# A change to a kernel

A Trainium2 kernel in raw Bass for eight cores. Each change is traced through the code before it is run; then its result is given, and at the end why.

## The inputs

From the reference program:

~~~python
D_MODEL = 4096
BATCH = 2
SEQ = 4096
DEPTH = 1
CHUNK = 64
Q_BLOCK = 128
D_MIX = D_MODEL
D_CONV = D_MIX // 2
CONV_WIDTH = 3
N_HEADS = 16
V_HEAD_DIM = 128
D_ATTN = N_HEADS * V_HEAD_DIM
QK_NOPE_DIM = 128
ROPE_DIM = 64
QK_HEAD_DIM = QK_NOPE_DIM + ROPE_DIM
Q_LORA = 1024
KV_LORA = 512
ROPE_THETA = 10000.0
NORM_EPS = 1e-6
ATTN_SCALE = QK_HEAD_DIM ** -0.5
PROJ_SIZES = (D_CONV, D_CONV, D_CONV, D_CONV, Q_LORA, KV_LORA, ROPE_DIM, D_ATTN)
D_IN_PROJ = sum(PROJ_SIZES)
PROJ_SPLITS = tuple(int(v) for v in np.cumsum(PROJ_SIZES)[:-1])
kernel_name = "hymba_shortconv_mla_hybrid_block"
def setup_inputs(seed: int = 0) -> dict:
    key = jax.random.key(seed)
    ks = jax.random.split(key, 12)
    nrm = jax.random.normal
    return {
        "x": nrm(ks[0], (BATCH, SEQ, D_MODEL), jnp.float32),
        "g_in": 1.0 + 0.02 * nrm(ks[1], (DEPTH, D_MODEL), jnp.float32),
        "w_in": nrm(ks[2], (DEPTH, D_MODEL, D_IN_PROJ), jnp.float32) * D_MODEL ** -0.5,
        "conv_w": nrm(ks[3], (DEPTH, CONV_WIDTH, D_CONV), jnp.float32) * CONV_WIDTH ** -0.5,
        "q_norm_g": 1.0 + 0.02 * nrm(ks[4], (DEPTH, Q_LORA), jnp.float32),
        "w_uq": nrm(ks[5], (DEPTH, Q_LORA, N_HEADS * QK_HEAD_DIM), jnp.float32) * Q_LORA ** -0.5,
        "kv_norm_g": 1.0 + 0.02 * nrm(ks[6], (DEPTH, KV_LORA), jnp.float32),
        "w_ukv": nrm(ks[7], (DEPTH, KV_LORA, N_HEADS * (QK_NOPE_DIM + V_HEAD_DIM)), jnp.float32) * KV_LORA ** -0.5,
        "w_out": nrm(ks[8], (DEPTH, D_MIX, D_MODEL), jnp.float32) * D_MIX ** -0.5,
        "g_final": 1.0 + 0.02 * nrm(ks[9], (D_MODEL,), jnp.float32),
    }
~~~

## The kernel

This version passes the check below. Parts that the changes do not touch are left out, as marked.

~~~python
import contextlib
import numpy as np
import concourse.bass as bass
import concourse.mybir as mybir
from concourse.bass_utils import run_bass_kernel_spmd
F32 = mybir.dt.float32
BF16 = mybir.dt.bfloat16
AF = mybir.ActivationFunctionType
ALU = mybir.AluOpType
AX = mybir.AxisListType
NCORES = 8
D = 4096
S = 4096
NMT = 93
EPS = 1e-6
ATTN_SCALE = 192 ** -0.5
CHUNK = 64
NPIECE = 16
HALO = 2
PIECE = CHUNK + HALO
XW = NPIECE * PIECE
GRP = 192
class Tr:
    __slots__ = ("lastw", "readers", "sem", "cnt", "name")
    def __init__(self, name="", over=()):
        self.lastw = None
        self.readers = {}
        self.sem = None
        self.cnt = 0
        self.name = name
        for o in over:
            for ev in ([o.lastw] if o.lastw is not None else []) + list(o.readers.values()):
                self.note(ev)
    def note(self, ev):
        key = ev[1].eng if ev[0] == "c" else id(ev[1])
        old = self.readers.get(key)
        if old is None or (ev[1].pos >= old[1].pos if ev[0] == "c" else ev[2] >= old[2]):
            self.readers[key] = ev
class Ins:
    __slots__ = ("eng", "fn", "deps", "signal", "ordinal", "dma_tr", "dma_val", "pos")
    def __init__(self, eng, fn, deps, pos):
        self.eng = eng
        self.fn = fn
        self.deps = deps
        self.signal = False
        self.ordinal = 0
        self.dma_tr = None
        self.dma_val = 0
        self.pos = pos
ENGS = ("pe", "act", "dve", "pool", "sp")
class Prog:
    def __init__(self):
        self.ins = {e: [] for e in ENGS}
        self.last = {e: None for e in ENGS}
        self.dma_trs = []
        self.sync_same_engine = True
    def _deps(self, eng, reads, writes):
        deps = []
# ... lines 59 to 75 left out
        return out
    def add(self, eng, fn, reads=(), writes=()):
        ins = Ins(eng, fn, self._deps(eng, reads, writes), len(self.ins[eng]))
        ev = ("c", ins)
        for t in reads:
            t.note(ev)
        for t in writes:
            t.lastw = ev
            t.readers = {}
        self.ins[eng].append(ins)
        self.last[eng] = ins
        return ins
    def dma(self, eng, fn, reads=(), writes=(), sem_tr=None):
        ins = Ins(eng, fn, self._deps(eng, reads, writes), len(self.ins[eng]))
        if sem_tr is None:
# ... lines 91 to 94 left out
        ins.dma_tr = sem_tr
        ins.dma_val = sem_tr.cnt
# ... lines 97 to 104 left out
    def join(self, trs):
        evs = [t.lastw for t in trs if t.lastw is not None]
        for ev in evs:
            if ev[0] == "c":
                ev[1].signal = True
        for e in ENGS:
            self.ins[e].append(Ins(e, None, list(evs), len(self.ins[e])))
    def drain_sp(self):
        evs = []
        for e in ("pe", "act", "dve", "pool"):
            if self.last[e] is not None:
                self.last[e].signal = True
                evs.append(("c", self.last[e]))
        for t in self.dma_trs:
            evs.append(("d", t, t.cnt))
        self.ins["sp"].append(Ins("sp", None, list(evs), len(self.ins["sp"])))
    def emit(self, nc, stack):
        esem = {e: stack.enter_context(nc.semaphore("sem_" + e)) for e in ("pe", "act", "dve", "pool")}
        for i, t in enumerate(self.dma_trs):
            t.sem = stack.enter_context(nc.semaphore("dsem%d" % i))
# ... lines 125 to 131 left out
        def run(ename, eng):
            waited = {}
            for i in self.ins[ename]:
                need = {}
                for d in i.deps:
                    if d[0] == "c":
                        sem, val, key = esem[d[1].eng], d[1].ordinal, d[1].eng
                    else:
                        sem, val, key = d[1].sem, d[2], id(d[1])
                    if waited.get(key, 0) >= val:
                        continue
                    if key not in need or need[key][1] < val:
# ... lines 144 to 155 left out
        def _(e):
            run("pe", e)
        @block.scalar
        def _(e):
            run("act", e)
        @block.vector
        def _(e):
            run("dve", e)
        @block.gpsimd
        def _(e):
            run("pool", e)
        @block.sync
        def _(e):
            run("sp", e)
A_CONST = 0
A_YZ = 2048
A_CQG = A_YZ + 32768
A_RQ = A_CQG + 16384
A_B = A_RQ + 8192
ARENA = 212800
def build_program(dbg=False):
    nc = bass.Bass("TRN2", target_bir_lowering=False)
    P = Prog()
    def din(name, shape):
        return nc.dram_tensor(name, list(shape), F32, kind="ExternalInput").ap()
# ... lines 181 to 196 left out
    out = nc.dram_tensor("out", [1024, D], F32, kind="ExternalOutput").ap()
    yc_d = nc.dram_tensor("yc_spill", [8, 128, 16, 128], BF16, kind="Internal").ap()
    stack = contextlib.ExitStack()
    with stack:
        arena = stack.enter_context(nc.sbuf_tensor("arena", [128, ARENA // 4], F32))
        psall = stack.enter_context(nc.psum_tensor("psall", [128, 4096], F32))
        psb = [psall[:, 512 * i:512 * (i + 1)] for i in range(8)]
        tps = [Tr("ps%d" % i) for i in range(8)]
        def v32(off, n):
            assert off % 4 == 0 and off + 4 * n <= ARENA, (off, n)
            return arena[:, off // 4: off // 4 + n]
        def v16(off, n):
            assert off % 4 == 0 and off + 2 * n <= ARENA, (off, n)
            return arena[:, off // 4: off // 4 + n // 2].bitcast(BF16)
        class Bump:
            def __init__(self, off, end):
                self.off, self.end = off, end
            def take(self, nbytes):
                o = self.off
                self.off += (nbytes + 3) // 4 * 4
                assert self.off <= self.end, (self.off, self.end)
                return o
            def f32(self, n):
                return v32(self.take(4 * n), n)
            def b16(self, n):
                return v16(self.take(2 * n), n)
        cb = Bump(A_CONST, A_YZ)
# ... lines 224 to 232 left out
        dmat = cb.f32(128)
        ones_bf = cb.b16(128)
        t_const = Tr("const")
        t_gin = Tr("gin")
# ... lines 237 to 242 left out
        def act_tables():
            P.add("act", lambda e: e.preload_act_table_set("natural_log_exp_and_others"))
        def silu_table():
            P.add("act", lambda e: e.preload_act_table(AF.Silu))
        def mm(out_, lhsT, rhs, start, stop, reads, writes):
            P.add("pe", lambda e: e.matmul(out_, lhsT, rhs, start=start, stop=stop), reads=reads, writes=writes)
        def act(out_, in_, func, reads, writes, scale=1.0, bias=0.0, accum=None):
            if accum is None:
                P.add("act", lambda e: e.activation(out=out_, in_=in_, func=func, scale=scale, bias=bias),
                      reads=reads, writes=writes)
            else:
                P.add("act", lambda e: e.activation(out=out_, in_=in_, func=func, scale=scale, bias=bias, accum_out=accum),
                      reads=reads, writes=writes)
        def tt(out_, a, b, op, reads, writes, eng="dve"):
            P.add(eng, lambda e: e.tensor_tensor(out=out_, in0=a, in1=b, op=op), reads=reads, writes=writes)
        def ts(out_, a, s, op, reads, writes, eng="dve"):
            P.add(eng, lambda e: e.tensor_scalar(out=out_, in0=a, scalar1=s, scalar2=None, op0=op), reads=reads, writes=writes)
        def stt(out_, a, s, b, op0, op1, reads, writes):
            P.add("dve", lambda e: e.scalar_tensor_tensor(out=out_, in0=a, scalar=s, in1=b, op0=op0, op1=op1),
                  reads=reads, writes=writes)
        def rsqrt(out_, in_, scale, reads, writes):
            act(out_, in_, AF.Ln, reads + [t_eps], writes, scale=scale, bias=eps_ap)
            act(out_, out_, AF.Exp, writes, writes, scale=-0.5)
        YZ = v16(A_YZ, 16384).rearrange("p (f t) -> p f t", f=16)
        t_yz = [[Tr() for _ in range(2)] for _ in range(16)]
        CQG = v16(A_CQG, 8192).rearrange("p (k t) -> p k t", k=8)
        t_cqg = [[Tr() for _ in range(2)] for _ in range(8)]
        rqb = [v32(A_RQ + b * 2048, 512) for b in range(2)]
        csq = [v32(A_RQ + 4096 + b * 2048, 512) for b in range(2)]
        t_rqb = [Tr(), Tr()]
        t_csq = [Tr(), Tr()]
        bb = Bump(A_B, ARENA)
        o_xg = bb.take(32 * XW * 2)
        XG = v16(o_xg, 32 * XW).rearrange("p (k t) -> p k t", k=32)
        t_xg = [Tr() for _ in range(32)]
        o_ws = bb.take(5 * 8192)
        WS = [v16(o_ws + b * 8192, 4096).rearrange("p (k c) -> p k c", k=32) for b in range(5)]
        t_ws = [Tr("ws%d" % b) for b in range(5)]
        o_cko = bb.take(8192 + 2048)
        CKO = v16(o_cko, 4096).rearrange("p (k t) -> p k t", k=4)
# ... lines 283 to 296 left out
        def pieces(ap):
            return ap.rearrange("p (n c) -> p n c", c=PIECE)
        def own(ap, bi):
            return pieces(ap)[:, 8 * bi:8 * bi + 8, HALO:PIECE]
        def q64(ap):
            return ap.rearrange("p (n c) -> p n c", c=CHUNK)
        rb_own = [own(rb, b) for b in range(2)]
        nw = [0]
        def wload(m, after=()):
            i = nw[0] % 5
            nw[0] += 1
            P.dma("pool", lambda e: e.dma_start(out=WS[i], in_=w_in_t[m], max_dma_last_dim=8192), reads=after,
                  writes=[t_ws[i]])
        wq_next = [0]
        def wtile():
            i = wq_next[0] % 5
            wq_next[0] += 1
            return WS[i], t_ws[i]
# ... lines 315 to 323 left out
        NXS = 7
        xst = [v32(A_YZ + b * 4224, XW) for b in range(NXS)]
        t_xst = [Tr() for _ in range(NXS)]
        NXQ = 4
# ... lines 328 to 331 left out
        for kc in range(32):
# ... lines 333 to 352 left out
        for b in range(NT0):
            t_ws[b] = Tr("ws%db" % b, over=t_w0[b])
        t_rbo = [Tr(), Tr()]
        for bi in range(2):
            rsqrt(rb_own[bi], q64(psb[bi]), 1.0 / D, [tps[bi]], [t_rbo[bi]])
        for kc in range(32):
# ... lines 359 to 364 left out
        nev = [0]
        def q_evac(j, banks):
            for bi in range(2):
                eb, sb = nev[0] % 3, nev[0] % 6
                nev[0] += 1
                tt(q64(evq[eb]), q64(psb[banks[bi]]), rb_own[bi], ALU.mult, [tps[banks[bi]], t_rbo[bi]], [t_evq[eb]])
                act(sqq[sb], evq[eb], AF.Square, [t_evq[eb]], [t_sqq[sb]])
                ts(CQG[:, j, bi * 512:(bi + 1) * 512], evq[eb], g_q_t[:, j:j + 1], ALU.mult, [t_evq[eb], t_const], [t_cqg[j][bi]])
                yield lambda sb=sb, bi=bi, j=j: mm(psb[bi], ones_bf, sqq[sb], j == 0, j == 7, [t_sqq[sb], t_const], [tps[bi]])
        def proj(banks, ws, tw):
            for kc in range(32):
                for bi in range(2):
                    mm(psb[banks[bi]], ws[:, kc, :], own(XG[:, kc, :], bi), kc == 0, kc == 31, [tw, t_xg[kc]], [tps[banks[bi]]])
        def proj3(banks, ws, tw):
            for kc in range(32):
                for j in range(3):
                    mm(psb[banks[j]][:, 0:352], ws[:, kc, :], XG[:, kc, 352 * j:352 * (j + 1)], kc == 0, kc == 31,
                       [tw, t_xg[kc]], [tps[banks[j]]])
# ... lines 383 to 396 left out
        CT = v32(o, XW)
        U = v32(o + 4224, XW)
        CC = v32(o + 8448, 1024)
        YS = [v16(o + 12544 + b * 2048, 1024) for b in range(2)]
# ... lines 401 to 407 left out
        def banks_of(n):
            if ptr[0] == 0:
                ptr[0] = 3
                return [6, 7, 2]
            r = [(ptr[0] + i) % 8 for i in range(n)]
            ptr[0] += n
            return r
# ... lines 415 to 417 left out
        def wnx():
            if onext[0] < len(order):
                wload(order[onext[0]])
                onext[0] += 1
# ... lines 422 to 503 left out
        for bi in range(2):
# ... lines 505 to 510 left out
        def k2own():
            for bi in range(2):
                mm(psb[kbk[bi]], dmat, tkr[bi], True, True, [t_tkr[bi], t_const], [tps[kbk[bi]]])
                act(K2O[:, bi * 512:(bi + 1) * 512], psb[kbk[bi]], AF.Copy, [tps[kbk[bi]]], [t_k2o[bi]])
# ... lines 515 to 550 left out
        for hh in range(16):
# ... lines 552 to 568 left out
        CKVN = v16(o_xg, 16384).rearrange("p (k t) -> p k t", k=4)
        K2 = v16(o_xg + 32768, 4096)
        t_ckvn = [Tr(over=t_xg) for _ in range(16)]
        t_k2 = [Tr(over=t_xg) for _ in range(16)]
        def drain(g):
            for _ in g:
                pass
# ... lines 576 to 587 left out
        for bi in range(2):
# ... lines 589 to 600 left out
        def slot_tail(i):
            for j in range(4):
                mm(psb[6][:, 0:GRP], ones_bf, cksq[:, j, :], j == 0, j == 3, [t_cksq, t_const], [tps[6]])
            mm(psb[7][:, 0:GRP], dmat, tks, True, True, [t_tks, t_const], [tps[7]])
            rsqrt(rkvs, psb[6][:, 0:GRP], 1.0 / 512, [tps[6]], [t_rkvs])
            c0 = 256 * i + 64
            for m in range(4):
                stt(CKVN[:, m, c0:c0 + GRP], ckfs[i % 2][:, m, :], g_kv_t[:, m:m + 1], rkvs, ALU.mult, ALU.mult,
                    [t_ckfs[i % 2][m], t_rkvs, t_const], [t_ckvn[i]])
            act(K2[:, c0:c0 + GRP], psb[7][:, 0:GRP], AF.Copy, [tps[7]], [t_k2[i]])
# ... lines 611 to 634 left out
        prev = [t for row in t_xo for t in row] + t_ws + t_sst + t_ssqb + t_rbs + [t_rkvs, t_cksq, t_tks, t_rb] + t_cso + \
            [t for row in t_ckfs for t in row] + own_tmp + conv_tmp
        ab = Bump(o_xg + 40960, o_rb2)
        KH = [ab.b16(4096) for _ in range(2)]
        t_kh = [[Tr(over=prev) for _ in range(8)] for _ in range(2)]
        VH = [ab.b16(8192).rearrange("p (t d) -> p t d", t=32) for _ in range(2)]
        t_vh = [[Tr(over=prev) for _ in range(16)] for _ in range(2)]
        QN = [ab.b16(1024).rearrange("p (b t) -> p b t", b=2) for _ in range(2)]
        TQ = [ab.b16(1024).rearrange("p (b t) -> p b t", b=2) for _ in range(2)]
        t_qn = [[Tr(over=prev), Tr(over=prev)] for _ in range(2)]
        t_tq = [[Tr(over=prev), Tr(over=prev)] for _ in range(2)]
        NPT = 6
        PT = [ab.b16(1024).rearrange("p (k c) -> p k c", k=2) for _ in range(NPT)]
        t_pt = [Tr(over=prev) for _ in range(NPT)]
        ACC = [ab.f32(1024).rearrange("p (k c) -> p k c", k=2) for _ in range(3)]
        t_acc = [Tr(over=prev) for _ in range(3)]
        ab = Bump(o_rb2, ARENA)
        WQ = [ab.b16(2048).rearrange("p (k c) -> p k c", k=8) for _ in range(2)]
        WKV = [ab.b16(2048).rearrange("p (k c) -> p k c", k=4) for _ in range(2)]
        t_wq = [Tr(over=t_xo[0]) for _ in range(2)]
        t_wkv = [Tr(over=t_xo[0] if b == 0 else t_sst) for b in range(2)]
        SA = [ab.f32(512) for _ in range(2)]
        t_sa = [Tr(over=prev) for _ in range(2)]
        HI = [ab.b16(512) for _ in range(2)]
        LO = [ab.b16(512) for _ in range(2)]
        t_hi = [Tr(over=prev) for _ in range(2)]
        t_lo = [Tr(over=prev) for _ in range(2)]
        rc = [ab.f32(512) for _ in range(2)]
        t_rc = [Tr(over=prev) for _ in range(2)]
        def hload(hh):
            P.dma("pool", lambda e: e.dma_start(out=WQ[hh % 2], in_=w_uq_t[hh], max_dma_last_dim=8192), writes=[t_wq[hh % 2]])
        def pload(pr):
            P.dma("pool", lambda e: e.dma_start(out=WKV[pr % 2], in_=w_ukv_t[pr], max_dma_last_dim=8192), writes=[t_wkv[pr % 2]])
        hload(0)
        pload(0)
        hload(1)
        pload(1)
        nfb = [0]
        fbanks = [6, 7, 0, 1, 2, 3]
        def fbank():
            nfb[0] += 1
            return fbanks[nfb[0] % len(fbanks)]
        def fill_q(h):
            hb = h % 2
            wq = WQ[hb]
            for bi in range(2):
                for part in range(2):
                    bank = fbank()
                    for kc in range(8):
                        mm(psb[bank], wq[:, kc, part * 128:(part + 1) * 128], CQG[:, kc, bi * 512:(bi + 1) * 512],
                           kc == 0, kc == 7, [t_wq[hb], t_cqg[kc][bi]], [tps[bank]])
                        if kc == 3:
                            yield 4
                    if part == 0:
                        tt(QN[hb][:, bi, :], psb[bank], rqb[bi], ALU.mult, [tps[bank], t_rqb[bi]], [t_qn[hb][bi]])
                    else:
                        tt(TQ[hb][:, bi, :], psb[bank], csq[bi], ALU.mult, [tps[bank], t_csq[bi]], [t_tq[hb][bi]])
                    yield 4
            if h + 2 < 16:
                hload(h + 2)
        def fill_k(h):
            hb = h % 2
            pr, hp = divmod(h, 2)
            wkv, twkv = WKV[pr % 2], t_wkv[pr % 2]
            for s in range(8):
                bank = fbank()
                for kc in range(4):
                    mm(psb[bank], wkv[:, kc, hp * 128:(hp + 1) * 128], CKVN[:, kc, s * 512:(s + 1) * 512], kc == 0, kc == 3,
                       [twkv, t_ckvn[2 * s], t_ckvn[2 * s + 1]], [tps[bank]])
                act(KH[hb][:, s * 512:(s + 1) * 512], psb[bank], AF.Copy, [tps[bank]], [t_kh[hb][s]])
                yield 4
        def fill_v(pr, lo, hi):
            vb = pr % 2
            wkv, twkv = WKV[vb], t_wkv[vb]
            for g in range(lo, hi):
                bank = fbank()
                for t2 in range(2):
                    c0 = (2 * g + t2) * 128
                    for kc in range(4):
                        mm(psb[bank][:, t2 * 256:(t2 + 1) * 256], CKVN[:, kc, c0:c0 + 128], wkv[:, kc, 256:512],
                           kc == 0, kc == 3, [twkv, t_ckvn[g]], [tps[bank]])
                src = psb[bank].rearrange("p (t d) -> p t d", t=2)
                if g % 2 == 0:
                    P.add("dve", lambda e, src=src, g=g: e.tensor_copy(out=VH[vb][:, 2 * g:2 * g + 2, :], in_=src),
                          reads=[tps[bank]], writes=[t_vh[vb][g]])
                else:
                    act(VH[vb][:, 2 * g:2 * g + 2, :], src, AF.Copy, [tps[bank]], [t_vh[vb][g]])
                yield 4
        def filler(h):
            if h + 1 < 16:
                yield from fill_q(h + 1)
                yield from fill_k(h + 1)
            pr, hp = divmod(h, 2)
            if pr + 1 < 8:
                yield from fill_v(pr + 1, 8 * hp, 8 * hp + 8)
            if hp == 1 and pr + 2 < 8:
                pload(pr + 2)
        drain(fill_q(0))
        drain(fill_k(0))
        drain(fill_v(0, 0, 16))
        fbanks = [6, 7]
        seq = [(0, 0), (0, 1), (0, 2)]
        for i in range(5):
            seq += [(1, i), (0, 3 + i)]
        seq += [(1, i) for i in range(5, 16)]
        nseq = len(seq)
        units = [(h, half, g) for h in range(16) for half, g in seq]
        LAG = 3
        def col0(half, g):
            return 64 * g if half == 0 else 64 * max(0, g - 8)
        def pair(buf):
            return psall[:, 1024 * buf:1024 * buf + 1024].rearrange("p (k c) -> p k c", k=2)
        def QK(gi):
            h, half, g = units[gi]
            hb, buf, c0 = h % 2, gi % 2, col0(half, g)
            for k2 in range(2):
                kt = 2 * g + k2
                bank = 2 * buf + k2
                mm(psb[bank][:, c0:512], KH[hb][:, kt * 128:(kt + 1) * 128], QN[hb][:, half, c0:512], True, False,
                   [t_kh[hb][kt // 4], t_qn[hb][half]], [tps[bank]])
                mm(psb[bank][:, c0:512], K2[:, kt * 128:(kt + 1) * 128], TQ[hb][:, half, c0:512], False, True,
                   [t_k2[g], t_tq[hb][half]], [tps[bank]])
        def soft(gi):
            h, half, g = units[gi]
            buf, pb, c0 = gi % 2, gi % NPT, col0(half, g)
            act(PT[pb][:, :, c0:512], pair(buf)[:, :, c0:512], AF.Exp, [tps[2 * buf], tps[2 * buf + 1]], [t_pt[pb]], scale=ATTN_SCALE)
            if g // 8 == half:
                for k2 in range(2):
                    dg = PT[pb][:, k2, c0:c0 + 64]
                    P.add("pool", lambda e, dg=dg, k2=k2: e.tensor_scalar(out=dg, in0=dg, scalar1=vis[:, k2:k2 + 1], scalar2=0.0,
                                                                          op0=ALU.min, op1=ALU.max), reads=[t_pt[pb]], writes=[t_pt[pb]])
        def sums(gi):
            h, half, g = units[gi]
            pb, c0 = gi % NPT, col0(half, g)
            a = (2 * h + half) % 3
            if g == 0:
                P.add("dve", lambda e: e.tensor_copy(out=ACC[a], in_=PT[pb]), reads=[t_pt[pb]], writes=[t_acc[a]])
            else:
                tt(ACC[a][:, :, c0:512], PT[pb][:, :, c0:512], ACC[a][:, :, c0:512], ALU.add, [t_pt[pb], t_acc[a]], [t_acc[a]])
        def PV(gi):
            h, half, g = units[gi]
            pb, c0, vb, hp = gi % NPT, col0(half, g), (h // 2) % 2, h % 2
            for k2 in range(2):
                kt = 2 * g + k2
                mm(psb[4 + half][:, c0:512], VH[vb][:, kt, hp * 128:(hp + 1) * 128], PT[pb][:, k2, c0:512], kt == 0,
                   kt == (15 if half == 0 else 31), [t_vh[vb][g], t_pt[pb]], [tps[4 + half]])
        def fin_a(h, half):
            a = (2 * h + half) % 3
            tt(SA[half], ACC[a][:, 0, :], ACC[a][:, 1, :], ALU.add, [t_acc[a]], [t_sa[half]])
            act(HI[half], SA[half], AF.Copy, [t_sa[half]], [t_hi[half]])
            tt(LO[half], SA[half], HI[half], ALU.subtract, [t_sa[half], t_hi[half]], [t_lo[half]])
        def fin_b(h, half):
            bank = 4 if h == 15 and half == 1 else fbank()
            mm(psb[bank], ones_bf, HI[half], True, False, [t_hi[half]], [tps[bank]])
            mm(psb[bank], ones_bf, LO[half], False, True, [t_lo[half]], [tps[bank]])
            act(rc[half], psb[bank], AF.Ln, [tps[bank]], [t_rc[half]])
            act(rc[half], rc[half], AF.Exp, [t_rc[half]], [t_rc[half]], scale=-1.0)
        def fin_c(h, half):
            yz, ty = YZ[:, h, 512 * half:512 * half + 512], t_yz[h][half]
            tt(rc[half], rc[half], yz, ALU.mult, [t_rc[half], ty], [t_rc[half]])
            tt(yz, psb[4 + half], rc[half], ALU.mult, [tps[4 + half], t_rc[half]], [ty])
        YC = v16(o_xg, 16384).rearrange("p (t f c) -> p t f c", t=8, f=16)
        t_yc = []
        o_wo = [A_CQG + b * 4096 for b in range(6)] + [o_xg + 32768, o_xg + 36864]
        NWO = 8
        WO = [v16(o, 2048).rearrange("p (k c) -> p k c", k=4) for o in o_wo]
        t_wo = []
        nwo = [0]
        def woload():
            i = nwo[0]
            if i < 64:
                nwo[0] += 1
                ct, kg = divmod(i, 8)
                P.dma("pool", lambda e: e.dma_start(out=WO[i % NWO], in_=w_out_t[ct, kg], max_dma_last_dim=8192), writes=[t_wo[i % NWO]])
        def omm(bank, t, kg, wi):
            wo, two = WO[wi % NWO], t_wo[wi % NWO]
            for kcc in range(4):
                kc = 4 * kg + kcc
                ysrc, ty = (YC[:, t, kc, :], t_yc[t]) if kc < 16 else (YZ[:, kc - 16, t * 128:(t + 1) * 128], t_yz[kc - 16][t // 4])
                mm(psb[bank], ysrc, wo[:, kcc, :], kc == 0, kc == 31, [two, ty], [tps[bank]])
        def fill_o():
            for t in (6, 7):
                for kg in range(4):
                    omm(t, t, kg, kg)
                    yield 4
        todo = {}
        def later(step, fn):
            todo.setdefault(step, []).append(fn)
        wt = [0.45 + 2 * 0.000833 * (512 - col0(half, g)) for half, g in seq]
        cols = [6 * (512 - col0(half, g)) for half, g in seq]
        QK(0)
        ntot = len(units)
        for h in range(16):
            fl = filler(h)
            ftot = 96 if h < 14 else (64 if h == 14 else 32)
            if h == 15:
                fl = fill_o()
            total = sum(cols) + 512 * ftot
            done = 0
            spent = 0
            for ui in range(nseq):
                gi = h * nseq + ui
                _, half, g = units[gi]
                if gi + 1 < ntot:
                    QK(gi + 1)
# ... lines 840 to 842 left out
                if g == (7 if half == 0 else 15):
                    later(gi + 2, lambda h=h, half=half: fin_a(h, half))
                    later(gi + 4, lambda h=h, half=half: fin_b(h, half))
                    later(gi + 6, lambda h=h, half=half: fin_c(h, half))
                for fn in todo.pop(gi, []):
                    fn()
                spent += cols[ui]
                goal = (sum(wt[:ui + 1]) / sum(wt) * 1.03 * total - spent) / 512
                if h == 15:
                    goal = 4 * max(0, ui - 15)
                while done < min(goal, ftot):
                    done += next(fl, 1000)
                if ui == nseq - 2:
                    drain(fl)
                if gi >= LAG:
                    PV(gi - LAG)
# ... lines 859 to 865 left out
        for gi in range(ntot, ntot + 7):
# ... lines 867 to 872 left out
        assert not todo
# ... lines 874 to 876 left out
        prev2 = t_wq + t_wkv + [t for g in (t_kh, t_vh, t_qn, t_tq) for row in g for t in row] + t_pt + t_sa + t_hi + t_lo + \
            t_acc + t_rc
        NH = 6 * 512
        hb_ = Bump(o_xg + 40960, ARENA)
        H = hb_.f32(8 * NH).rearrange("p (t c) -> p t c", t=8)
        SX = [hb_.f32(1024) for _ in range(2)] + [v32(o_xg + b * 4096, 1024) for b in range(6)]
        GF = [hb_.f32(512) for _ in range(2)]
        GF2 = v32(hb_.off - 4096, 1024)
        JUNK = hb_.b16(512)
# ... lines 886 to 890 left out
        t_ssq = [[Tr() for _ in range(8)] for _ in range(8)]
        def xr_load(ct):
            P.dma("sp", lambda e: e.dma_start(
                out=H[:, :, ct * 512:(ct + 1) * 512],
                in_=xres[:, ct * 512:(ct + 1) * 512].rearrange("(t p) c -> p t c", p=128)), writes=[t_hd[ct]])
        def sx_load(t):
            P.dma("sp", lambda e: e.dma_start(out=SX[t], in_=xres[t * 128:(t + 1) * 128, NH:D]), writes=[t_sx[t]])
        def gf_load(ct):
            P.dma("sp", lambda e: e.dma_start(out=GF[ct % 2], in_=gfin_d[:, ct * 512:(ct + 1) * 512]), writes=[t_gf[ct % 2]])
        gf_load(0)
        for ct in range(6):
# ... lines 902 to 906 left out
        t_o = [Tr("out%d" % i) for i in range(4)]
        def sq(src, t, c, reads):
            act(JUNK, src, AF.Square, reads, [t_ssq[t][c], t_junk], accum=ssq[:, t * 8 + c:t * 8 + c + 1])
        def ev6(t):
            s, ts_ = SX[t][:, 0:512], t_sx[t]
            tt(s, psb[t], s, ALU.add, [tps[t], ts_], [ts_])
            sq(s, t, 6, [ts_])
        for ct in range(7):
            for kg in range(8):
                for t in range(8):
                    if ct > 0 or kg > 3 or t < 6:
                        omm(t, t, kg, ct * 8 + kg)
                woload()
# ... lines 920 to 950 left out
            P.dma("sp", lambda e, t=t: e.dma_start(out=out[t * 128:(t + 1) * 128, 0:NH], in_=H[:, t, :]), reads=thr, sem_tr=t_o[0])
            stt(SX[t], SX[t], rs, GF2, ALU.mult, ALU.mult, [t_sx[t], t_tot[t]] + t_gf, [t_sx[t]])
            P.dma("sp", lambda e, t=t: e.dma_start(out=out[t * 128:(t + 1) * 128, NH:D], in_=SX[t]), reads=[t_sx[t]], sem_tr=t_o[1])
        P.drain_sp()
        P.emit(nc, stack)
    return nc
def _tile_w(w, cols, kc):
    sub = w[:, cols]
    return np.ascontiguousarray(sub.reshape(kc, 128, len(cols)).transpose(1, 0, 2))
# ... lines 960 to 976 left out
    for m, cols in enumerate(col_tiles):
# ... lines 978 to 980 left out
        cols = np.concatenate([h * 192 + ar(128), h * 192 + 128 + perm])
        w_uq_t[h] = _tile_w(w_uq[0], cols, 8)
    w_ukv_t = np.empty((8, 128, 4, 512), np.float32)
    for pr in range(8):
        h0, h1 = 2 * pr, 2 * pr + 1
        cols = np.concatenate([h0 * 256 + ar(128), h1 * 256 + ar(128), h0 * 256 + 128 + ar(128), h1 * 256 + 128 + ar(128)])
        w_ukv_t[pr] = _tile_w(w_ukv[0], cols, 4)
    w_out_t = np.ascontiguousarray(w_out[0].reshape(8, 4, 128, 8, 512).transpose(3, 0, 2, 1, 4))
    dmat = np.zeros((128, 128), np.float32)
# ... lines 990 to 1002 left out
def _rope_table():
    pos = np.arange(S, dtype=np.float32)
    inv_freq = (1.0 / (np.float32(10000.0) ** (np.arange(0, 64, 2, dtype=np.float32) / np.float32(64)))).astype(np.float32)
    ang = (pos[:, None] * inv_freq[None, :]).astype(np.float32)
    c = np.cos(ang).astype(np.float32).T
    s = np.sin(ang).astype(np.float32).T
    return np.concatenate([c, c, -s, s], axis=0)
# ... lines 1010 to 1043 left out
~~~

## The check

Each version is built for the chip and then run in the instruction-level simulator with its race detector on. The run must end, and the outputs must be finite and agree with the reference within bounds. A version can fail by a data race, a semaphore race, a deadlock, NaN or inf, wrong values, a read of memory that it has not written, or a refusal by the build. The simulator fills memory that was never written with NaN and refuses most reads of bytes that still belong to an earlier tile.

## Change 1, to the kernel above

~~~diff
--- before.py
+++ after.py
@@ -232,6 +232,7 @@
         eps_ap = cb.f32(1)
         dmat = cb.f32(128)
         ones_bf = cb.b16(128)
+        dmat_bf = cb.b16(128)
         t_const = Tr("const")
         t_gin = Tr("gin")
         t_cst = []
@@ -350,6 +351,8 @@
                 wload(3, [t_xg[kc]])
         wload(4, [t_xg[31]])
         P.join(t_cst + [t_gin, t_ones, t_eps])
+        t_dbf = Tr("dbf")
+        P.add("dve", lambda e: e.tensor_copy(out=dmat_bf, in_=dmat), writes=[t_dbf])
         for b in range(NT0):
             t_ws[b] = Tr("ws%db" % b, over=t_w0[b])
         t_rbo = [Tr(), Tr()]
@@ -646,8 +649,12 @@
         NPT = 6
         PT = [ab.b16(1024).rearrange("p (k c) -> p k c", k=2) for _ in range(NPT)]
         t_pt = [Tr(over=prev) for _ in range(NPT)]
-        ACC = [ab.f32(1024).rearrange("p (k c) -> p k c", k=2) for _ in range(3)]
-        t_acc = [Tr(over=prev) for _ in range(3)]
+        ACC = [ab.f32(1024).rearrange("p (k c) -> p k c", k=2) for _ in range(2)]
+        t_acc = [Tr(over=prev) for _ in range(2)]
+        TP = [ab.b16(512) for _ in range(2)]
+        t_tp = [Tr(over=prev) for _ in range(2)]
+        POS = ab.f32(512)
+        t_pos = Tr(over=prev)
         ab = Bump(o_rb2, ARENA)
         WQ = [ab.b16(2048).rearrange("p (k c) -> p k c", k=8) for _ in range(2)]
         WKV = [ab.b16(2048).rearrange("p (k c) -> p k c", k=4) for _ in range(2)]
@@ -669,91 +676,139 @@
         pload(0)
         hload(1)
         pload(1)
-        nfb = [0]
-        fbanks = [6, 7, 0, 1, 2, 3]
-        def fbank():
-            nfb[0] += 1
-            return fbanks[nfb[0] % len(fbanks)]
-        def fill_q(h):
+        LOHI = (slice(0, 64), slice(64, 128))
+        def q_out(h, bi, part, bank):
             hb = h % 2
-            wq = WQ[hb]
-            for bi in range(2):
-                for part in range(2):
-                    bank = fbank()
-                    for kc in range(8):
-                        mm(psb[bank], wq[:, kc, part * 128:(part + 1) * 128], CQG[:, kc, bi * 512:(bi + 1) * 512],
-                           kc == 0, kc == 7, [t_wq[hb], t_cqg[kc][bi]], [tps[bank]])
-                        if kc == 3:
-                            yield 4
-                    if part == 0:
-                        tt(QN[hb][:, bi, :], psb[bank], rqb[bi], ALU.mult, [tps[bank], t_rqb[bi]], [t_qn[hb][bi]])
-                    else:
-                        tt(TQ[hb][:, bi, :], psb[bank], csq[bi], ALU.mult, [tps[bank], t_csq[bi]], [t_tq[hb][bi]])
-                    yield 4
-            if h + 2 < 16:
-                hload(h + 2)
-        def fill_k(h):
-            hb = h % 2
+            if part == 0:
+                tt(QN[hb][:, bi, :], psb[bank], rqb[bi], ALU.mult, [tps[bank], t_rqb[bi]], [t_qn[hb][bi]])
+            else:
+                tt(TP[bi], psb[bank], csq[bi], ALU.mult, [tps[bank], t_csq[bi]], [t_tp[bi]])
+        def r_out(h, bi, bank):
+            if bi == 0:
+                act(TQ[h % 2][:, bi, :], psb[bank], AF.Copy, [tps[bank]], [t_tq[h % 2][bi]])
+            else:
+                P.add("dve", lambda e: e.tensor_copy(out=TQ[h % 2][:, bi, :], in_=psb[bank]), reads=[tps[bank]], writes=[t_tq[h % 2][bi]])
+        def k_out(h, s, bank):
+            act(KH[h % 2][:, s * 512:(s + 1) * 512], psb[bank], AF.Copy, [tps[bank]], [t_kh[h % 2][s]])
+        def v_out(pr, g, bank):
+            src = psb[bank].rearrange("p (t d) -> p t d", t=2)
+            dst = VH[pr % 2][:, 2 * g:2 * g + 2, :]
+            if g % 2 == 0:
+                P.add("dve", lambda e: e.tensor_copy(out=dst, in_=src), reads=[tps[bank]], writes=[t_vh[pr % 2][g]])
+            else:
+                act(dst, src, AF.Copy, [tps[bank]], [t_vh[pr % 2][g]])
+        def q_ops(h, bi, part):
+            wq, hb = WQ[h % 2], h % 2
+            return [(slice(0, 512), (lambda r, kc=kc: wq[r, kc, part * 128:(part + 1) * 128]),
+                     (lambda r, kc=kc: CQG[r, kc, bi * 512:(bi + 1) * 512]), [t_wq[hb], t_cqg[kc][bi]], kc == 0, kc == 7) for kc in range(8)]
+        def r_ops(bi):
+            return [(slice(0, 512), (lambda r: dmat_bf[r, :]), (lambda r: TP[bi][r, :]), [t_dbf, t_tp[bi]], True, True)]
+        def k_ops(h, s):
             pr, hp = divmod(h, 2)
             wkv, twkv = WKV[pr % 2], t_wkv[pr % 2]
-            for s in range(8):
-                bank = fbank()
-                for kc in range(4):
-                    mm(psb[bank], wkv[:, kc, hp * 128:(hp + 1) * 128], CKVN[:, kc, s * 512:(s + 1) * 512], kc == 0, kc == 3,
-                       [twkv, t_ckvn[2 * s], t_ckvn[2 * s + 1]], [tps[bank]])
-                act(KH[hb][:, s * 512:(s + 1) * 512], psb[bank], AF.Copy, [tps[bank]], [t_kh[hb][s]])
-                yield 4
-        def fill_v(pr, lo, hi):
-            vb = pr % 2
-            wkv, twkv = WKV[vb], t_wkv[vb]
-            for g in range(lo, hi):
-                bank = fbank()
-                for t2 in range(2):
-                    c0 = (2 * g + t2) * 128
-                    for kc in range(4):
-                        mm(psb[bank][:, t2 * 256:(t2 + 1) * 256], CKVN[:, kc, c0:c0 + 128], wkv[:, kc, 256:512],
-                           kc == 0, kc == 3, [twkv, t_ckvn[g]], [tps[bank]])
-                src = psb[bank].rearrange("p (t d) -> p t d", t=2)
-                if g % 2 == 0:
-                    P.add("dve", lambda e, src=src, g=g: e.tensor_copy(out=VH[vb][:, 2 * g:2 * g + 2, :], in_=src),
-                          reads=[tps[bank]], writes=[t_vh[vb][g]])
-                else:
-                    act(VH[vb][:, 2 * g:2 * g + 2, :], src, AF.Copy, [tps[bank]], [t_vh[vb][g]])
-                yield 4
+            return [(slice(0, 512), (lambda r, kc=kc: wkv[r, kc, hp * 128:(hp + 1) * 128]),
+                     (lambda r, kc=kc: CKVN[r, kc, s * 512:(s + 1) * 512]), [twkv, t_ckvn[2 * s], t_ckvn[2 * s + 1]], kc == 0, kc == 3)
+                    for kc in range(4)]
+        def v_ops(pr, g):
+            wkv, twkv = WKV[pr % 2], t_wkv[pr % 2]
+            return [(slice(256 * t2, 256 * t2 + 256), (lambda r, kc=kc, t2=t2: CKVN[r, kc, (2 * g + t2) * 128:(2 * g + t2 + 1) * 128]),
+                     (lambda r, kc=kc: wkv[r, kc, 256:512]), [twkv, t_ckvn[g]], kc == 0, kc == 3) for t2 in range(2) for kc in range(4)]
+        def whole(bank, ops):
+            for cs, wf, xf, reads, st, sp in ops:
+                mm(psb[bank][:, cs], wf(slice(0, 128)), xf(slice(0, 128)), st, sp, reads, [tps[bank]])
+        def halves(banks, ops, phase, lo, hi):
+            for i in range(lo, hi):
+                for r in range(2):
+                    o = (r + phase) % 2
+                    cs, wf, xf, reads, st, sp = ops[o][i]
+                    mm(psb[banks[o]][:, cs], wf(LOHI[r]), xf(LOHI[r]), st and phase == 0, sp and phase == 1, reads, [tps[banks[o]]])
+        def group(ops, n, fin):
+            out = []
+            for phase in range(2):
+                for lo in range(0, len(ops[0]), n):
+                    out.append([not out, lambda phase=phase, lo=lo: halves((6, 7), ops, phase, lo, min(lo + n, len(ops[0])))])
+            last = out[-1][1]
+            def end():
+                last()
+                fin()
+            out[-1][1] = end
+            return out
         def filler(h):
+            pr, hp = divmod(h, 2)
+            chunks = []
             if h + 1 < 16:
-                yield from fill_q(h + 1)
-                yield from fill_k(h + 1)
-            pr, hp = divmod(h, 2)
+                for bi in range(2):
+                    chunks += group((q_ops(h + 1, bi, 0), q_ops(h + 1, bi, 1)), 4,
+                                    lambda bi=bi: (q_out(h + 1, bi, 0, 6), q_out(h + 1, bi, 1, 7)))
+                last = chunks[-1][1]
+                def qend():
+                    last()
+                    if h + 3 < 16:
+                        hload(h + 3)
+                chunks[-1][1] = qend
+                for s in range(0, 8, 2):
+                    chunks += group((k_ops(h + 1, s), k_ops(h + 1, s + 1)), 4, lambda s=s: (k_out(h + 1, s, 6), k_out(h + 1, s + 1, 7)))
+                    if s == 0:
+                        chunks += group((r_ops(0), r_ops(1)), 1, lambda: (r_out(h + 1, 0, 6), r_out(h + 1, 1, 7)))
             if pr + 1 < 8:
-                yield from fill_v(pr + 1, 8 * hp, 8 * hp + 8)
+                for g in range(8 * hp, 8 * hp + 8, 2):
+                    chunks += group((v_ops(pr + 1, g), v_ops(pr + 1, g + 1)), 8, lambda g=g: (v_out(pr + 1, g, 6), v_out(pr + 1, g + 1, 7)))
             if hp == 1 and pr + 2 < 8:
-                pload(pr + 2)
-        drain(fill_q(0))
-        drain(fill_k(0))
-        drain(fill_v(0, 0, 16))
-        fbanks = [6, 7]
-        seq = [(0, 0), (0, 1), (0, 2)]
-        for i in range(5):
-            seq += [(1, i), (0, 3 + i)]
-        seq += [(1, i) for i in range(5, 16)]
+                last2 = chunks[-1][1]
+                def vend():
+                    last2()
+                    pload(pr + 2)
+                chunks[-1][1] = vend
+            return chunks
+        pbanks = [6, 7, 0, 1, 2, 3]
+        npb = [0]
+        def pbank():
+            npb[0] += 1
+            return pbanks[npb[0] % 6]
+        for bi in range(2):
+            for part in range(2):
+                b = pbank()
+                whole(b, q_ops(0, bi, part))
+                q_out(0, bi, part, b)
+        hload(2)
+        for s in range(8):
+            b = pbank()
+            whole(b, k_ops(0, s))
+            k_out(0, s, b)
+            if s == 1:
+                for bi in range(2):
+                    b = pbank()
+                    whole(b, r_ops(bi))
+                    r_out(0, bi, b)
+        for g in range(16):
+            b = pbank()
+            whole(b, v_ops(0, g))
+            v_out(0, g, b)
+        seq = []
+        for half, n in ((0, 8), (1, 16)):
+            for i in range(n // 2):
+                seq += [(half, i), (half, n - 1 - i)]
         nseq = len(seq)
         units = [(h, half, g) for h in range(16) for half, g in seq]
+        first_of = (seq[0], seq[8])
+        last_of = (seq[7], seq[23])
         LAG = 3
         def col0(half, g):
             return 64 * g if half == 0 else 64 * max(0, g - 8)
         def pair(buf):
             return psall[:, 1024 * buf:1024 * buf + 1024].rearrange("p (k c) -> p k c", k=2)
-        def QK(gi):
+        def QK(gi, step):
             h, half, g = units[gi]
             hb, buf, c0 = h % 2, gi % 2, col0(half, g)
-            for k2 in range(2):
-                kt = 2 * g + k2
-                bank = 2 * buf + k2
-                mm(psb[bank][:, c0:512], KH[hb][:, kt * 128:(kt + 1) * 128], QN[hb][:, half, c0:512], True, False,
-                   [t_kh[hb][kt // 4], t_qn[hb][half]], [tps[bank]])
-                mm(psb[bank][:, c0:512], K2[:, kt * 128:(kt + 1) * 128], TQ[hb][:, half, c0:512], False, True,
-                   [t_k2[g], t_tq[hb][half]], [tps[bank]])
+            for r in range(2):
+                k2 = r if step == 0 else 1 - r
+                kt, bank, rows = 2 * g + k2, 2 * buf + k2, LOHI[r]
+                if step < 2:
+                    mm(psb[bank][:, c0:512], KH[hb][rows, kt * 128:(kt + 1) * 128], QN[hb][rows, half, c0:512], step == 0, False,
+                       [t_kh[hb][kt // 4], t_qn[hb][half]], [tps[bank]])
+                else:
+                    mm(psb[bank][:, c0:512], K2[rows, kt * 128:(kt + 1) * 128], TQ[hb][rows, half, c0:512], False, True,
+                       [t_k2[g], t_tq[hb][half]], [tps[bank]])
         def soft(gi):
             h, half, g = units[gi]
             buf, pb, c0 = gi % 2, gi % NPT, col0(half, g)
@@ -766,33 +821,40 @@
         def sums(gi):
             h, half, g = units[gi]
             pb, c0 = gi % NPT, col0(half, g)
-            a = (2 * h + half) % 3
             if g == 0:
-                P.add("dve", lambda e: e.tensor_copy(out=ACC[a], in_=PT[pb]), reads=[t_pt[pb]], writes=[t_acc[a]])
+                P.add("dve", lambda e: e.tensor_copy(out=ACC[half], in_=PT[pb]), reads=[t_pt[pb]], writes=[t_acc[half]])
             else:
-                tt(ACC[a][:, :, c0:512], PT[pb][:, :, c0:512], ACC[a][:, :, c0:512], ALU.add, [t_pt[pb], t_acc[a]], [t_acc[a]])
+                tt(ACC[half][:, :, c0:512], PT[pb][:, :, c0:512], ACC[half][:, :, c0:512], ALU.add, [t_pt[pb], t_acc[half]], [t_acc[half]])
         def PV(gi):
             h, half, g = units[gi]
             pb, c0, vb, hp = gi % NPT, col0(half, g), (h // 2) % 2, h % 2
             for k2 in range(2):
                 kt = 2 * g + k2
-                mm(psb[4 + half][:, c0:512], VH[vb][:, kt, hp * 128:(hp + 1) * 128], PT[pb][:, k2, c0:512], kt == 0,
-                   kt == (15 if half == 0 else 31), [t_vh[vb][g], t_pt[pb]], [tps[4 + half]])
+                for r in range(2):
+                    mm(psb[4 + r][:, c0:512], VH[vb][LOHI[r], kt, hp * 128:(hp + 1) * 128], PT[pb][LOHI[r], k2, c0:512], kt == 0,
+                       (half, g) in last_of and k2 == 1, [t_vh[vb][g], t_pt[pb]], [tps[4 + r]])
+            if (half, g) in last_of:
+                assert not open_pos
+                open_pos.append((h, half))
+                act(POS, psb[4], AF.Copy, [tps[4]], [t_pos])
+                tt(POS, psb[5], POS, ALU.add, [tps[5], t_pos], [t_pos])
         def fin_a(h, half):
-            a = (2 * h + half) % 3
-            tt(SA[half], ACC[a][:, 0, :], ACC[a][:, 1, :], ALU.add, [t_acc[a]], [t_sa[half]])
+            tt(SA[half], ACC[half][:, 0, :], ACC[half][:, 1, :], ALU.add, [t_acc[half]], [t_sa[half]])
             act(HI[half], SA[half], AF.Copy, [t_sa[half]], [t_hi[half]])
             tt(LO[half], SA[half], HI[half], ALU.subtract, [t_sa[half], t_hi[half]], [t_lo[half]])
-        def fin_b(h, half):
-            bank = 4 if h == 15 and half == 1 else fbank()
-            mm(psb[bank], ones_bf, HI[half], True, False, [t_hi[half]], [tps[bank]])
-            mm(psb[bank], ones_bf, LO[half], False, True, [t_lo[half]], [tps[bank]])
-            act(rc[half], psb[bank], AF.Ln, [tps[bank]], [t_rc[half]])
+        def fin_b(h, half, banks):
+            for src, tr, i in ((HI, t_hi, 0), (LO, t_lo, 1)):
+                for r in range(2):
+                    mm(psb[banks[r]], ones_bf[LOHI[r], :], src[half][LOHI[r], :], i == 0, i == 1, [tr[half]], [tps[banks[r]]])
+            act(rc[half], psb[banks[0]], AF.Copy, [tps[banks[0]]], [t_rc[half]])
+            tt(rc[half], psb[banks[1]], rc[half], ALU.add, [tps[banks[1]], t_rc[half]], [t_rc[half]])
+            act(rc[half], rc[half], AF.Ln, [t_rc[half]], [t_rc[half]])
             act(rc[half], rc[half], AF.Exp, [t_rc[half]], [t_rc[half]], scale=-1.0)
         def fin_c(h, half):
+            assert open_pos.pop() == (h, half)
             yz, ty = YZ[:, h, 512 * half:512 * half + 512], t_yz[h][half]
             tt(rc[half], rc[half], yz, ALU.mult, [t_rc[half], ty], [t_rc[half]])
-            tt(yz, psb[4 + half], rc[half], ALU.mult, [tps[4 + half], t_rc[half]], [ty])
+            tt(yz, POS, rc[half], ALU.mult, [t_pos, t_rc[half]], [ty])
         YC = v16(o_xg, 16384).rearrange("p (t f c) -> p t f c", t=8, f=16)
         t_yc = []
         o_wo = [A_CQG + b * 4096 for b in range(6)] + [o_xg + 32768, o_xg + 36864]
@@ -812,50 +874,66 @@
                 kc = 4 * kg + kcc
                 ysrc, ty = (YC[:, t, kc, :], t_yc[t]) if kc < 16 else (YZ[:, kc - 16, t * 128:(t + 1) * 128], t_yz[kc - 16][t // 4])
                 mm(psb[bank], ysrc, wo[:, kcc, :], kc == 0, kc == 31, [two, ty], [tps[bank]])
-        def fill_o():
-            for t in (6, 7):
-                for kg in range(4):
-                    omm(t, t, kg, kg)
-                    yield 4
+        def o_ops(t):
+            return [(slice(0, 512), (lambda r, kc=kc: YC[r, t, kc, :]), (lambda r, kc=kc: WO[kc // 4][r, kc % 4, :]), [t_wo[kc // 4], t_yc[t]],
+                     kc == 0, False) for kc in range(16)]
         todo = {}
+        pend = []
+        open_pos = []
         def later(step, fn):
             todo.setdefault(step, []).append(fn)
-        wt = [0.45 + 2 * 0.000833 * (512 - col0(half, g)) for half, g in seq]
-        cols = [6 * (512 - col0(half, g)) for half, g in seq]
-        QK(0)
         ntot = len(units)
+        pvq = []
+        for k2 in range(2):
+            mm(psb[k2], KH[0][:, k2 * 128:(k2 + 1) * 128], QN[0][:, 0, :], True, False, [t_kh[0][0], t_qn[0][0]], [tps[k2]])
+        for k2 in range(2):
+            mm(psb[k2], K2[LOHI[k2], k2 * 128:(k2 + 1) * 128], TQ[0][LOHI[k2], 0, :], False, True, [t_k2[0], t_tq[0][0]], [tps[k2]])
         for h in range(16):
-            fl = filler(h)
-            ftot = 96 if h < 14 else (64 if h == 14 else 32)
-            if h == 15:
-                fl = fill_o()
-            total = sum(cols) + 512 * ftot
+            fl = filler(h) if h < 15 else []
+            nfl = len(fl)
             done = 0
-            spent = 0
             for ui in range(nseq):
                 gi = h * nseq + ui
                 _, half, g = units[gi]
+                def fill(pos):
+                    start = not fl or fl[0][0]
+                    if start and pend:
+                        hh, hf = pend.pop(0)
+                        fin_b(hh, hf, (6, 7))
+                        later(gi + 2, lambda: fin_c(hh, hf))
+                        if hh == 15:
+                            fl.extend(group((o_ops(6), o_ops(7)), 4, lambda: None))
+                        return 0
+                    if not fl or (pos == 2 and start):
+                        return 0
+                    if pos == 2 and (h == 15 or done >= nfl * (ui + 1) / 20):
+                        return 0
+                    fl.pop(0)[1]()
+                    return 1
                 if gi + 1 < ntot:
-                    QK(gi + 1)
+                    QK(gi + 1, 0)
                 soft(gi)
                 if gi > 1:
                     sums(gi - 2)
-                if g == (7 if half == 0 else 15):
+                if (half, g) in last_of:
                     later(gi + 2, lambda h=h, half=half: fin_a(h, half))
-                    later(gi + 4, lambda h=h, half=half: fin_b(h, half))
-                    later(gi + 6, lambda h=h, half=half: fin_c(h, half))
+                    if h < 15 or half == 0:
+                        later(gi + 4, lambda h=h, half=half: pend.append((h, half)))
                 for fn in todo.pop(gi, []):
                     fn()
-                spent += cols[ui]
-                goal = (sum(wt[:ui + 1]) / sum(wt) * 1.03 * total - spent) / 512
-                if h == 15:
-                    goal = 4 * max(0, ui - 15)
-                while done < min(goal, ftot):
-                    done += next(fl, 1000)
-                if ui == nseq - 2:
-                    drain(fl)
                 if gi >= LAG:
-                    PV(gi - LAG)
+                    pvq.append(gi - LAG)
+                if pvq and units[pvq[-1]][1:] not in first_of:
+                    for i in pvq:
+                        PV(i)
+                    pvq = []
+                done += fill(1)
+                if gi + 1 < ntot:
+                    QK(gi + 1, 1)
+                    QK(gi + 1, 2)
+                done += fill(2)
+                if h < 15 and ui == nseq - 2:
+                    assert not fl, (h, len(fl))
             if h == 14:
                 t_yc = [Tr("yc%d" % t, over=t_ckvn) for t in range(8)]
                 for t in (6, 7, 0, 1, 2, 3, 4, 5):
@@ -863,19 +941,21 @@
                 t_wo = [Tr("wo%d" % b, over=[t for row in t_cqg for t in row] + t_rqb + t_csq) for b in range(6)]
                 for _ in range(6):
                     woload()
-        for gi in range(ntot, ntot + 7):
+        for gi in range(ntot, ntot + 4):
             if gi - 2 < ntot:
                 sums(gi - 2)
             for fn in todo.pop(gi, []):
                 fn()
             if gi - LAG < ntot:
                 PV(gi - LAG)
-        assert not todo
+        assert not fl and not todo and not pend and not pvq, (todo, pend, pvq)
+        fin_b(15, 1, (4, 5))
+        fin_c(15, 1)
         t_wo += [Tr("wo%d" % b, over=t_k2) for b in (6, 7)]
         woload()
         woload()
         prev2 = t_wq + t_wkv + [t for g in (t_kh, t_vh, t_qn, t_tq) for row in g for t in row] + t_pt + t_sa + t_hi + t_lo + \
-            t_acc + t_rc
+            t_acc + t_rc + t_tp + [t_pos]
         NH = 6 * 512
         hb_ = Bump(o_xg + 40960, ARENA)
         H = hb_.f32(8 * NH).rearrange("p (t c) -> p t c", t=8)
@@ -913,10 +993,18 @@
             sq(s, t, 6, [ts_])
         for ct in range(7):
             for kg in range(8):
-                for t in range(8):
-                    if ct > 0 or kg > 3 or t < 6:
+                if ct > 0 or kg > 3:
+                    for t in range(8):
                         omm(t, t, kg, ct * 8 + kg)
-                woload()
+                elif kg == 3:
+                    for ts_, kgs in ((range(4), range(4)), (range(4, 6), range(4))):
+                        for k4 in kgs:
+                            for t in ts_:
+                                omm(t, t, k4, k4)
+                    for _ in range(3):
+                        woload()
+                if ct > 0 or kg > 2:
+                    woload()
             if ct == 6:
                 ev6(0)
                 ev6(1)
~~~

### Trace

1. Hunks in order.
- `dmat_bf`: 256 B more in `cb`, filled by a DVE copy of `dmat` after `P.join`, tracker `t_dbf`.
- `ACC` goes from 3 to 2; `TP` (2×512 bf16) and `POS` (512 f32) are added.
- The fillers become op lists, run `whole` (128 rows) in the prologue or as `halves` (64-row tiles, two phases, banks 6/7). `TQ` becomes `dmat_bf`ᵀ·`TP`.
- New `seq` order, `first_of`, `last_of`.
- `QK` in three steps of 64-row matmuls on banks `2*buf`, `2*buf+1`.
- `sums`/`fin_a` use `ACC[half]`; `PV` splits rows over banks 4/5, summed into `POS`; `fin_b` splits over two banks; `fin_c` reads `POS`.
- `o_ops`, a unit-0 prologue, `fill`/`pend`/`pvq` scheduling, a shorter tail, `prev2` extended.
- `ct == 0` of the output projection is reordered.

2. Space. `ab` loses 4096 B (one `ACC`) and gains 2×1024 + 2048 = 4096 B, so the total is unchanged. The `cb` total cannot be formed, since lines 224 to 232 are left out. `dmat_bf` is first read by `r_ops` under `t_dbf`, and its source is loaded before the `join`.

3. Rope path. The values of `dmat` are left out. Before, `K2` = `dmat`ᵀ·`tkr` was contracted over 128 rows against q·`csq`. Now `TQ` = `dmat_bf`ᵀ·`TP` is contracted over 64 rows against `K2[rows]`. This is the same score if `dmat` folds the two halves and duplicates the sum, the form the table `[c, c, -s, s]` fits; the printed lines do not settle it. `TP[bi]` is written in `q_out` (chunks 4 and 8) and read in chunks 11 and 12 under `t_tp`.

4. Do the build-time asserts hold? For h = 1..13: q 8 + k 8 + r 2 + v 8 = 26 chunks, with limit 1.3·(ui+1) at pos 2. `done` after each ui: 2, 3, 4, 4 (ui3 runs `fin_b`), 6, 8, 10, 11, 12, 13, 14, 14 (ui11 runs `fin_b`), 16, 18, 20, 21, 22, 24, 25, 26 at ui19. `fl` is empty before ui22. For h = 14 there are 18 chunks, one per ui, `fin_b` at pos 2 of ui3 and ui11, finished at ui17. For h = 15, `fin_b` runs at ui3 and ui11, and the 8 `o_ops` chunks run at ui12..19.
`open_pos`: last of half 0 is ui7, its `PV` at ui10, `fin_c` at ui13. Last of half 1 is ui23, `PV` at the next ui2, `fin_c` at ui5. Appends and pops alternate. In the tail, `fin_a(15,1)` at ntot+1 follows `sums(ntot-1)`, and `PV(ntot-1)` runs at ntot+2. Every assert is met.

5. `ACC[half]` and `PT`. `ACC[0]` is read by `fin_a` at ui9 and recopied at the next ui2; `ACC[1]` is read at the next ui1 and recopied at ui10. `seq` starts each half with g = 0, c0 = 0, so the copy comes first and covers all columns. The deferred `PV(0)` runs at ui4, before `soft` reuses `PT[0]` at ui6.

6. Written-bits in `QK`, `PV`, q, k, r, o, `fin_b`. The Trainium skill, "PSUM — Partial Sum Buffer", states that a matmul with `first_mm` clears the bits of the whole bank on the quadrants it writes, and that a later matmul without it overwrites where the bit is clear. In `QK`, step 0 starts bank 2buf (rows lo) and bank 2buf+1 (rows hi); steps 1 and 2 add the other row half and the rope term on the same columns c0:512. One start per bank. `PV` starts banks 4 and 5 once each at kt = 0 over 0:512. The q, k, r and o lists use `slice(0, 512)` with a single `st`. `fin_b` starts at `i == 0` only. Each of these holds one group per bank.

7. Written-bits in `v_ops` under `halves`. The list is `for t2 in range(2) for kc in range(4)`, columns `slice(256 * t2, 256 * t2 + 256)`, `st = kc == 0`, so it has two starts, at i = 0 and i = 4. `group(..., 8, ...)` runs all 8 ops in phase 0, then all 8 in phase 1. Does the t2 = 0 partial sum survive? Bank 6, pr+1 = 1, g = 0, all 128 output partitions:
- phase 0, i = 0..3: rows 0:64, columns 0:256, start at i = 0; the partial sum builds and the bits are set.
- phase 0, i = 4: columns 256:512, `st and phase == 0` is True. The whole bank's bits clear, including 0:256.
- phase 1, i = 0: rows 64:128, columns 0:256, start False, bits clear, so it overwrites.
- phase 1, i = 1..3 add; i = 4..7 add correctly onto 256:512.
Columns 0:256 thus hold only the contraction over rows 64:128 of each kc, half of the 512 latent terms. Bank 7 loses its rows 64:128 half the same way. `v_out` copies this to `VH[..][:, 2g, :]`. Every even key tile of V is wrong for pairs 1..7, that is heads 2..15; first at h = 0, ui14/15 (chunks 19, 20). In the prologue `whole` finishes t2 = 0 before t2 = 1 starts, so pair 0 is right. The fault does not depend on timing.

8. Row tiles sharing a bank. The same page warns that different row tiles must not write one bank at the same time. Adjacent matmuls r = 0 and r = 1 always target different banks. A bank changes row tile between `QK` steps 0 and 1 and between phases 0 and 1. Between steps 0 and 1 stand `PV` or a fill chunk: at gi 0..2 a chunk, at ui3 and ui11 (where `PV` is deferred) a chunk or `fin_b`, otherwise `PV`. Between two chunks stand `QK` steps, since `fill` pops one per call. The Trainium skill, "TensorE: Matmul & The Clock Gate", states that matmuls start and end in program order, and each switch has matmuls of both row tiles on other banks in between. Whether `_deps` adds a PE-to-PE wait is left out. A conflict is not shown by the printed lines but stays possible, earliest at gi = 0.

9. Cross-engine PSUM and operands. `act(POS, psb[4])` and `tt(POS, psb[5], POS)` touch different banks, each with one PSUM input; the next `PV` start writes `tps[4]`, `tps[5]` after those reads. `fin_b` takes banks 6/7 only when `start` holds, so no filler group is open there. `lhsT` and `rhs` both use `LOHI[r]`, starting at partition 0 or 64.

10. Weights and output projection. `hload(h + 3)` follows the last q chunk reading `WQ[(h+1)%2]`; `pload(pr + 2)` overwrites `WKV[pr%2]` at odd h, whose chunks read pair pr+1. At ct = 0, kg = 3 runs t = 0..5 over k4 = 0..3, banks 6/7 already hold kc 0..15 from `o_ops`, and 3 + 1 `woload` calls match the former four, issued after the readers of `WO[0..3]`.

11. Weighing. The row-tile conflict of step 8 would be met earlier but is only possible, and the ordering keeps the tiles apart. On the chip, by the PSUM page, the overwrite of step 7 is certain on every schedule: half of the V tiles lose half their contraction in 14 of 16 heads, which passes through `PV`, `POS`, `YZ` and the output projection. The run should build and end, with finite outputs that miss the reference by more than the bounds.

Verdict before the run: it gives wrong values (chance of passing: 3 in 100).

### Result

The version failed with a data race.

~~~text
PsumBankConflict: PSUM bank conflict (core 0): PE WRITE(psall) and the earlier PE WRITE(psall) both use PSUM bank 3, partitions 0-31, and nothing orders them: the earlier instruction is PE instruction #10450 and engine PE is only synchronized with PE instructions through #10444. PSUM collision: two Tensor Engine matmuls from different row tiles (stationary operands at SBUF partitions 64 and 0, tiling mode 64x128) write the same PSUM bank quadrant (partitions 0-127 and 0-127) without ordering. The PE array runs different row tiles of one tiling mode concurrently; on trn2 this is NRT error 1004 (PSUM_COLLISION) at 4 or more fp32 columns per matmul and silently wrong sums at 1-2 columns.
Prior Instruction I-11301 :  PE Matmult out=[dt.float32@psall_set+1984:[[4096, 128], [1, 64]]] in=[dt.bfloat16@arena_set+6884800:[[106400, 64], [1, 64]], dt.bfloat16@arena_set+6861696:[[106400, 64], [1, 128]]] start_tensor_calc=True stop_tensor_calc=False tile_size=(64, 128) tile_position=(64, 0) 
Current Instruction I-11312 :  PE Matmult out=[dt.float32@psall_set+1984:[[4096, 128], [1, 64]]] in=[dt.bfloat16@arena_set+75200:[[106400, 64], [1, 64]], dt.bfloat16@arena_set+52096:[[106400, 64], [1, 128]]] start_tensor_calc=False stop_tensor_calc=False tile_size=(64, 128) tile_position=(0, 0) 
~~~

## Trying a fix

Step 8 left this open, with gi = 0 as its earliest place. Column 1984 is bank 3, column 448; weight element 52096 is key tile 15 of `KH[0]`, moving element 75200 column 448 of `QN[0]`, half 0. So this is `QK(1, ...)`, g = 7, k2 = 1. The earlier matmul, #10450, is step 0 on rows 64:128 (`k2 = r`); the current one is step 1 on rows 0:64 (`k2 = 1 - r`). Only a filler chunk stands between, and PE is synchronized only through #10444: program order is not enough. `halves` swaps row tiles between phases alike. A repair needs a wait or an explicit drain at each unread bank's swap, here a semaphore wait; `mm` sees every one. Step 7's second start in `v_ops` is also real and is mended.

~~~diff
--- before.py
+++ after.py
@@ -246,6 +246,14 @@
         def silu_table():
             P.add("act", lambda e: e.preload_act_table(AF.Silu))
-        def mm(out_, lhsT, rhs, start, stop, reads, writes):
-            P.add("pe", lambda e: e.matmul(out_, lhsT, rhs, start=start, stop=stop), reads=reads, writes=writes)
+        row_tile = {}
+        def mm(out_, lhsT, rhs, start, stop, reads, writes, rt=0):
+            bt = writes[0]
+            old = bt.lastw
+            swap = row_tile.get(id(bt), 0) != rt and not bt.readers
+            ins = P.add("pe", lambda e: e.matmul(out_, lhsT, rhs, start=start, stop=stop), reads=reads, writes=writes)
+            row_tile[id(bt)] = rt
+            if swap and old is not None and old[0] == "c" and old[1].eng == "pe":
+                old[1].signal = True
+                ins.deps = list(ins.deps) + [old]
         def act(out_, in_, func, reads, writes, scale=1.0, bias=0.0, accum=None):
             if accum is None:
@@ -713,5 +721,6 @@
             wkv, twkv = WKV[pr % 2], t_wkv[pr % 2]
             return [(slice(256 * t2, 256 * t2 + 256), (lambda r, kc=kc, t2=t2: CKVN[r, kc, (2 * g + t2) * 128:(2 * g + t2 + 1) * 128]),
-                     (lambda r, kc=kc: wkv[r, kc, 256:512]), [twkv, t_ckvn[g]], kc == 0, kc == 3) for t2 in range(2) for kc in range(4)]
+                     (lambda r, kc=kc: wkv[r, kc, 256:512]), [twkv, t_ckvn[g]], t2 == 0 and kc == 0, t2 == 1 and kc == 3)
+                    for t2 in range(2) for kc in range(4)]
         def whole(bank, ops):
             for cs, wf, xf, reads, st, sp in ops:
@@ -722,5 +731,6 @@
                     o = (r + phase) % 2
                     cs, wf, xf, reads, st, sp = ops[o][i]
-                    mm(psb[banks[o]][:, cs], wf(LOHI[r]), xf(LOHI[r]), st and phase == 0, sp and phase == 1, reads, [tps[banks[o]]])
+                    mm(psb[banks[o]][:, cs], wf(LOHI[r]), xf(LOHI[r]), st and phase == 0, sp and phase == 1, reads, [tps[banks[o]]],
+                       rt=1 + r)
         def group(ops, n, fin):
             out = []
@@ -806,8 +816,8 @@
                 if step < 2:
                     mm(psb[bank][:, c0:512], KH[hb][rows, kt * 128:(kt + 1) * 128], QN[hb][rows, half, c0:512], step == 0, False,
-                       [t_kh[hb][kt // 4], t_qn[hb][half]], [tps[bank]])
+                       [t_kh[hb][kt // 4], t_qn[hb][half]], [tps[bank]], rt=1 + r)
                 else:
                     mm(psb[bank][:, c0:512], K2[rows, kt * 128:(kt + 1) * 128], TQ[hb][rows, half, c0:512], False, True,
-                       [t_k2[g], t_tq[hb][half]], [tps[bank]])
+                       [t_k2[g], t_tq[hb][half]], [tps[bank]], rt=1 + r)
         def soft(gi):
             h, half, g = units[gi]
@@ -888,5 +898,6 @@
             mm(psb[k2], KH[0][:, k2 * 128:(k2 + 1) * 128], QN[0][:, 0, :], True, False, [t_kh[0][0], t_qn[0][0]], [tps[k2]])
         for k2 in range(2):
-            mm(psb[k2], K2[LOHI[k2], k2 * 128:(k2 + 1) * 128], TQ[0][LOHI[k2], 0, :], False, True, [t_k2[0], t_tq[0][0]], [tps[k2]])
+            mm(psb[k2], K2[LOHI[k2], k2 * 128:(k2 + 1) * 128], TQ[0][LOHI[k2], 0, :], False, True, [t_k2[0], t_tq[0][0]], [tps[k2]],
+               rt=1 + k2)
         for h in range(16):
             fl = filler(h) if h < 15 else []
~~~

Each swap on an unread bank now waits for that bank's last matmul; where a reader stood between, its wait already serves. The waits point backwards on PE, so they cannot deadlock. One start per V bank leaves columns 256:512 with clear bits, so their first write overwrites and phase 1 adds. Risks: the left-out lines of `emit` likely handle a PE wait on its own semaphore, and rope rests on the left-out `dmat` values. A pass is likelier than not. Chance of passing: 77 in 100.

The patched version passed the check.

The pass bears out the waits and the rope path within the bounds; `v_ops` was not run alone, nor the patched version on a chip. The patch cures the fault and keeps the row tiles. Waits are not the only possible repair: a bank that keeps one row tile, as banks 4 and 5 do in `PV`, needs none for this rule. The patch also orders the switches between 128-row and 64-row matmuls in the first unit's prologue and in `omm`, which the message does not ask for. The wait on PE's own semaphore rests on left-out lines.

## Why change 1 failed

The rule is the one that step 8 cites from the PSUM page: different row tiles may not access one bank at the same time, and software must synchronise them. In the passing kernel these matmuls contracted all 128 rows, one row tile, so queue order was enough. A real overlap harms a chip; whether the eight filler matmuls in between prevent one there was not measured here.

The trace in hindsight. Step 8 found the place, "earliest at gi = 0", but step 11 dismissed it: "only possible, and the ordering keeps the tiles apart". It assumed that program order plus matmuls on other banks in between counts as ordering. The TensorE page that step 8 cites also shows row-tile matmuls starting about 4 ns apart and overlapping while still starting and ending in order, so that order rules out no overlap. The check asks whether anything orders the pair, so this fault comes before any comparison of outputs.

That `_deps` adds no wait between such matmuls is shown only by the message. The V fault of step 7 was mended in the same patch, so no run shows its effect alone.

Step 7 has a slip: at h = 0, chunks 19 and 20 both run at ui14. The counts of step 4 hold.

To carry over. When a change splits matmuls into row tiles, list for each PSUM bank and quadrant every point where the writing row tile changes. Between the two matmuls, look for an explicit drain on PE or a semaphore wait that covers the earlier one: on it, on a later PE matmul, or on an instruction of another engine that waited for either. Queue order and matmuls placed in between are not such a wait.
